# A change to a kernel

A Trainium2 kernel in Tile for eight cores. Each change is traced through the code before it is run; then its result is given, and at the end why.

## The inputs

From the reference program:

~~~python
D_MODEL = 2048
BATCH = 1
SEQ = 256
DEPTH = 1
GRID_W = 64
CTX_LEN = 256
EPS = 1e-6
M_HEADS = 8
M_HEAD_DIM = 128
M_WIDTH = M_HEADS * M_HEAD_DIM
M_CHUNK = 128
CONV_K = 5
F_BIAS_LO = 3.0
F_BIAS_HI = 6.0
A_HEADS = 8
A_HALF_DIM = 64
A_V_DIM = 2 * A_HALF_DIM
A_WIDTH = A_HEADS * A_V_DIM
Q_BLOCK = 128
ROPE_BASE = 10000.0
P_HEADS = 8
N_KEYS = 128
N_EXPERTS = N_KEYS * N_KEYS
P_KEY_DIM = 256
P_TOPK = 16
TOKEN_BLOCK = 128
IN_SIZES = (M_WIDTH, M_WIDTH, M_WIDTH, M_WIDTH, 4 * M_HEADS, A_WIDTH, A_WIDTH, A_WIDTH, D_MODEL, D_MODEL)
P_IN = sum(IN_SIZES)
GATE_OFFSET = 4 * M_WIDTH
kernel_name = 'hybrid_mlstm_diffattn_peer_dit_layer'
_drawn_inputs = setup_float32
def setup_float32(seed: int = 0) -> dict:
    key = jax.random.key(0)
    ks = jax.random.split(key, 24)
    f32 = jnp.float32
    D = D_MODEL
    def nrm(k, shape, scale):
        return jax.random.normal(k, shape, f32) * scale
    f_bias = np.zeros((P_IN,), np.float32)
    f_lin = np.linspace(F_BIAS_LO, F_BIAS_HI, M_HEADS, dtype=np.float32)
    f_bias[GATE_OFFSET + M_HEADS:GATE_OFFSET + 2 * M_HEADS] = f_lin
    f_bias[GATE_OFFSET + 3 * M_HEADS:GATE_OFFSET + 4 * M_HEADS] = f_lin
    return {
        'x': nrm(ks[0], (BATCH, SEQ, D), 1.0),
        'c': nrm(ks[1], (BATCH, D), 1.0),
        'ctx': nrm(ks[2], (BATCH, CTX_LEN, D), 1.0),
        'c_ctx': nrm(ks[3], (D,), 1.0),
        'w_mod': nrm(ks[4], (DEPTH, D, 6 * D), 0.5 * D ** -0.5),
        'b_mod': nrm(ks[5], (DEPTH, 6 * D), 0.02),
        'norm1_w': 1.0 + nrm(ks[6], (DEPTH, D), 0.02),
        'w_in': nrm(ks[7], (DEPTH, D, P_IN), D ** -0.5),
        'b_in': nrm(ks[8], (DEPTH, P_IN), 0.02) + jnp.asarray(f_bias),
        'conv_w': nrm(ks[9], (DEPTH, CONV_K, 2 * M_WIDTH), CONV_K ** -0.5),
        'conv_b': nrm(ks[10], (DEPTH, 2 * M_WIDTH), 0.02),
        'm_norm_w': 1.0 + nrm(ks[11], (DEPTH, M_HEADS, M_HEAD_DIM), 0.02),
        'lambdas': nrm(ks[12], (DEPTH, 4, A_HALF_DIM), 0.1),
        'a_norm_w': 1.0 + nrm(ks[13], (DEPTH, A_V_DIM), 0.02),
        'w_pa': nrm(ks[14], (DEPTH, M_WIDTH, D), M_WIDTH ** -0.5),
        'w_pb': nrm(ks[15], (DEPTH, A_WIDTH, D), A_WIDTH ** -0.5),
        'w_out': nrm(ks[16], (DEPTH, D, D), D ** -0.5),
        'norm2_w': 1.0 + nrm(ks[17], (DEPTH, D), 0.02),
        'w_pq': nrm(ks[18], (DEPTH, D, P_HEADS * P_KEY_DIM), D ** -0.5),
        'sub_keys': nrm(ks[19], (DEPTH, P_HEADS, 2, N_KEYS, P_KEY_DIM // 2), (P_KEY_DIM // 2) ** -0.5),
        'expert_u': nrm(ks[20], (DEPTH, N_EXPERTS, D), D ** -0.5),
        'expert_v': nrm(ks[21], (DEPTH, N_EXPERTS, D), (P_HEADS * P_TOPK) ** -0.5),
        'final_norm_w': 1.0 + nrm(ks[22], (D,), 0.02),
    }
def setup_float32(seed=0):
    import zlib
    import numpy as np
    out = dict(_drawn_inputs(seed))
    spreads = {}
    factors = {'b_mod': 3.341,
     'norm1_w': 8.0,
     'conv_b': 30.315,
     'm_norm_w': 8.0,
     'lambdas': 7.283,
     'a_norm_w': 8.0,
     'norm2_w': 8.0,
     'w_pq': 3.797,
     'sub_keys': 3.756,
     'expert_u': 4.238,
     'expert_v': 3.782,
     'final_norm_w': 7.997}
    for name, (base, spread) in spreads.items():
        noise = np.random.default_rng([zlib.crc32(name.encode()), seed]).standard_normal(out[name].shape)
        drawn = base * np.exp(spread * noise) if base else spread * noise
        out[name] = jnp.asarray(drawn.astype(out[name].dtype))
    for name, factor in factors.items():
        out[name] = (out[name] * factor).astype(out[name].dtype)
    return out
def setup_inputs():
    return {k: jnp.asarray(v).astype(jnp.bfloat16) for k, v in setup_float32(0).items()}
~~~

## The kernel

This version passes the check below. Parts that the changes do not touch are left out, as marked.

~~~python
import numpy as np
import ml_dtypes
import concourse.bass as bass
from concourse import mybir
from concourse.kernels.custom_comms.mesh import tile_mesh_allgather_device, tile_mesh_alltoall_device
F = mybir.dt.float32
B = mybir.dt.bfloat16
H = mybir.dt.float16
U32 = mybir.dt.uint32
A = mybir.ActivationFunctionType
OP = mybir.AluOpType
AX = mybir.AxisListType
G8 = [list(range(8))]
# ... lines 14 to 16 left out
def input_shard_spec():
# ... lines 18 to 22 left out
        "sub_keys": (None, ALL, None, None, None),
        "m_norm_w": (None, ALL, None),
        "expert_u": (None, ALL, None),
        "expert_v": (None, ALL, None),
# ... lines 27 to 33 stand in the diff
            c[m * 64 + 32 + j, 128 + m * 64 + j] = -1.0
            c[m * 64 + j, 128 + m * 64 + 32 + j] = 1.0
    c[:, 256:384] = p[:, None] <= p[None, :]
    c[:, 384:512] = p[:, None] >= p[None, :]
# ... lines 38 to 40 left out
    c[:, 896:898] = 1.0
    c[:, 900:902] = 1.0
    for g in range(4):
        for i in range(4):
# ... lines 45 to 55 stand in the diff
    inv = (10000.0 ** (-np.arange(0, 32, 2, dtype=np.float32) / np.float32(32))).astype(np.float32)
# ... lines 57 to 69 stand in the diff
    V, S, P, T, Q = nc.vector, nc.scalar, nc.gpsimd, nc.tensor, nc.sync
    pid = nc.partition_id()
    dbg = dbg or (lambda name, ap: None)
    ins = {k: v[(slice(None),) * len(v.shape)] for k, v in ins.items()}
    x, ctx, w_in, w_mod = ins["x"], ins["ctx"], ins["w_in"], ins["w_mod"]
    cst_b = nc.inline_tensor(_const_bf16(), name="cst_b")
    cst_f = nc.inline_tensor(_const_f32(), name="cst_f")
    KB = 1024
    R1 = 0
    R2 = 80 * KB
    R3 = 146 * KB
    ptr = {"1": R1, "2": R2, "3": R3}
    lim = {"1": R2, "2": R3, "3": 207 * KB}
    import contextlib
    with contextlib.ExitStack() as st:
        pool = st.enter_context(tc.sbuf_pool(name="sb", bufs=1))
        pp = st.enter_context(tc.psum_pool(name="pp", bufs=8))
        first = contextlib.ExitStack()
        first.enter_context(tc.manual_schedule(engines={mybir.EngineType.PE, mybir.EngineType.DVE, mybir.EngineType.Activation}))
        offs = {}
        def at(name, shape, dt, reg, over=None):
            n = int(np.prod(shape[1:])) * {F: 4, B: 2, H: 2, U32: 4}[dt]
            if over is not None:
                o, m = offs[over]
                assert n <= m, (name, over)
                return pool.tile(shape, dt, name=name, tag=name, offset=o)
            o = ptr[reg]
            ptr[reg] = o + (n + 31) // 32 * 32
            offs[name] = (o, n)
            assert ptr[reg] <= lim[reg], (name, reg, ptr[reg], lim[reg])
            return pool.tile(shape, dt, name=name, tag=name, offset=o)
        def ps():
            return pp.tile([128, 512], F, name="ps", tag="ps")
        def bc(ap, shape):
            return ap.broadcast_to(shape)
        def mm(out, l, r, start, stop, **k):
            T.matmul(out, l, r, start=start, stop=stop, **k)
        STG = ptr["3"]
        ptr["3"] += 24 * KB
# ... lines 109 to 115 left out
        def stage(name, shape, dt):
            i = stg_i[0] % 3
            stg_i[0] += 1
            return pool.tile(shape, dt, name=name, tag=name, offset=STG + i * 8 * KB)
        epsT = at("epsT", [128, 1], F, "3")
        V.memset(epsT[:], EPS)
        zeroT = at("zeroT", [128, 1], F, "3")
        V.memset(zeroT[:], 0.0)
        lnT = at("lnT", [128, 1], F, "3")
# ... lines 125 to 131 stand in the diff
            mm(wps[:], warm[:, 0:128], warm[:], True, True)
        S.preload_act_table_set("natural_log_exp_and_others")
        cc = at("cc", [128, 2, 16], B, "2")
        S.dma_start(out=cc[:, 0, :], in_=ins["c"][0].rearrange("(p k) -> p k", p=128))
# ... lines 136 to 143 stand in the diff
        Q.dma_start(out=n1row[:], in_=ins["norm1_w"][:, bass.ds(pid * 256, 256)])
        def load_mod(j, off=None):
            if off is None:
                t = stage(f"wm{j}", [128, 16, 256], B)
            else:
                t = pool.tile([128, 16, 256], B, name=f"wm{j}", tag=f"wm{j}", offset=off)
            Q.dma_start(out=t[:], in_=w_mod[0].rearrange("(p k) f -> p k f", p=128)[:, :, bass.ds(pid * 256 + 2048 * j, 256)])
            return t
        wm0 = load_mod(0)
        wm1 = load_mod(1, R1 + 62 * KB)
        cs = stage("cs", [128, 2, 2048], B)
        Q.dma_start(out=cs[:], in_=ctx[0].rearrange("(a p) f -> p a f", p=128))
        prow = at("prow", [14, 128], B, "2")
        P.dma_start(out=prow[0:5, :], in_=ins["conv_w"][0, :, bass.ds(pid * 128, 128)])
        P.dma_start(out=prow[5:6, :], in_=ins["conv_b"][:, bass.ds(pid * 128, 128)])
        P.dma_start(out=prow[6:11, :], in_=ins["conv_w"][0, :, bass.ds(pid * 128 + 1024, 128)])
        P.dma_start(out=prow[11:12, :], in_=ins["conv_b"][:, bass.ds(pid * 128 + 1024, 128)])
        P.dma_start(out=prow[12:13, :], in_=ins["m_norm_w"][0])
        P.dma_start(out=prow[13:14, :], in_=ins["a_norm_w"])
        lamt = pool.tile([128, 4, 64], B, name="lamt", tag="lamt", offset=R1 + 79 * KB)
        P.dma_start(out=lamt[:].rearrange("p a b -> p (a b)"), in_=ins["lambdas"].rearrange("o a b -> o (a b)").broadcast_to([128, 256]))
        b_in = ins["b_in"]
        brow = at("brow", [1, 1440], B, "2")
        P.dma_start(out=brow[:, 512:896].rearrange("o (a f) -> o a f", a=3), in_=b_in[:, 4128:7200].rearrange("o (a f) -> o a f", a=3)[:, :, bass.ds(pid * 128, 128)])
        P.dma_start(out=brow[:, 0:512].rearrange("o (a f) -> o a f", a=4), in_=b_in[:, 0:4096].rearrange("o (a f) -> o a f", a=4)[:, :, bass.ds(pid * 128, 128)])
        P.dma_start(out=brow[:, 896:1408].rearrange("o (a f) -> o a f", a=2), in_=b_in[:, 7200:11296].rearrange("o (a f) -> o a f", a=2)[:, :, bass.ds(pid * 256, 256)])
        P.dma_start(out=brow[:, 1408:1440], in_=b_in[:, 4096:4128])
        ident = cb[:, 0:128]
        iota = cb[:, 768:896]
# ... lines 173 to 175 left out
        S.activation(ce[:], cF[:], A.Exp, scale=-1.0)
        V.tensor_scalar(ce[:], ce[:], 1.0, None, OP.add)
        V.reciprocal(ce[:], ce[:])
        V.tensor_tensor(cF[:], cF[:], ce[:], OP.mult)
        scT = at("scT", [128, 16, 4], H, "2")
# ... lines 181 to 184 left out
        V.tensor_tensor(lo, cFv, hi, OP.subtract)
        identF = at("identF", [128, 128], F, "3")
        P.tensor_copy(identF[:], ident)
        rotF = at("rotF", [128, 128], F, "2")
        P.tensor_copy(rotF[:], cb[:, 128:256])
        identH = at("identH", [128, 128], H, "3")
        P.tensor_copy(identH[:], ident)
        TFt = at("TF", [128, 640], B, "2")
        TF = TFt[:, :]
        selF = at("selF", [128, 12], F, "2")
        P.tensor_copy(selF[:], cb[:, 904:916])
        blkF = at("blkF", [128, 128], F, "3")
        P.tensor_copy(blkF[:], cb[:, 640:768])
        mskF = at("mskF", [128, 2, 128], F, "2")
        P.tensor_scalar(mskF[:].rearrange("p a b -> p (a b)"), cb[:, 256:512], -BIG, BIG, OP.mult, OP.add)
        def rstd(out, sumsq, n, bias=None):
            S.activation(out, sumsq, A.Ln, scale=1.0 / n, bias=epsT[:])
            S.activation(out, out, A.Exp, scale=-0.5, bias=(bias or zeroT)[:])
        xT = at("xT", [128, 16, 512], F, "2")
# ... lines 204 to 214 stand in the diff
            for a in range(2):
                i = 2 * b + a
                V.tensor_scalar(dh[:, i, :], ident, rs[:, b, a:a + 1], None, OP.mult)
                V.scalar_tensor_tensor(dl[:, i, :], ident, rs[:, b, a:a + 1], dh[:, i, :], OP.mult, OP.subtract)
        def flip_part(b, src, kk, copy):
            pt = ps()
            for e in range(2):
                for a in range(2):
                    o = pt[:, 256 * e + 128 * a:256 * e + 128 * a + 128]
                    l = src[:, a, 256 * kk + 128 * e:256 * kk + 128 * e + 128]
                    mm(o, l, dh[:, 2 * b + a, :], True, False)
                    mm(o, l, dl[:, 2 * b + a, :], False, True)
            copy(xT[:, 2 * kk:2 * kk + 2, 256 * b:256 * b + 256], pt[:].rearrange("p (e t) -> p e t", e=2))
        flip_stats(0, xs)
        for kk in range(8):
            flip_part(0, xs, kk, S.copy if kk % 2 else V.tensor_copy)
        def gemv(ptile, wts, js, width):
            n = len(wts)
            parts = 256 // width
            groups = [(a, h) for a in range(n) for h in range(parts)]
            V.memset(ptile[:, 0:width], 0.0)
            for k in range(16):
                for g, (a, h) in enumerate(groups):
                    mm(ptile[32 * g:32 * g + 4, 0:width], scT[:, k, :], wts[a][:, k, width * h:width * h + width], k == 0, False, tile_position=(0, 32 * g))
            for g, (a, h) in enumerate(groups):
                mm(ptile[32 * g:32 * g + 4, 0:width], cb[0:1, 900:904], bmrow[0:1, js[a], width * h:width * h + width], False, True, tile_position=(0, 32 * g))
        pm = ps()
        gemv(pm, (wm0, wm1), (0, 1), 128)
        rows1 = pool.tile([128, 128], F, name="rows1", tag="rows1", offset=R1 + 72 * KB)
        V.tensor_copy(rows1[:], pm[:, 0:128])
        pmt = ps()
# ... lines 246 to 251 stand in the diff
        V.tensor_copy(m1[:, :, :, 1], pmS[:, 0:4].rearrange("p (c b) -> p c b", b=2))
        for ct in range(2):
            m1_ready = V.tensor_scalar(m1[:, ct, :, 0], pmS[:, 4 + 2 * ct:6 + 2 * ct], 1.0, pmS[:, 8 + ct:9 + ct], OP.add, OP.mult)
        M1 = at("M1", [128, 8, 8], F, "2")
        tile_mesh_allgather_device(tc, M1[:], m1[:].rearrange("p a b c -> p (a b c)"), "R p f -> S p R f", replica_groups=G8)
# ... lines 257 to 263 stand in the diff
            return Q.dma_start(out=t[:], in_=w_in[0].rearrange("(k p) f -> p k f", p=128)[:, :, bass.ds(pid * n + base, n)])
# ... lines 265 to 271 stand in the diff
        Q.dma_start(out=wva[:, :, 0:128], in_=w_in[0].rearrange("(k p) f -> p k f", p=128)[:, :, bass.ds(pid * 128 + 6176, 128)])
        P.tensor_copy(wva[:, :, 128:132], wg[:].rearrange("p k (j h) -> p k j h", h=8)[:, :, :, bass.ds(pid, 1)].rearrange("p k j o -> p k (j o)"))
        load_w("km", 1024, 128)
        load_w("qm", 0, 128)
        load_w("vm", 2048, 128)
        bvrow = at("bvrow", [1, 260], B, "2")
        P.tensor_copy(bvrow[:, 0:128], brow[:, 768:896])
        P.tensor_copy(bvrow[:, 128:132], brow[:, 1408:1440].rearrange("p (j h) -> p j h", h=8)[:, :, bass.ds(pid, 1)].rearrange("p j o -> p (j o)"))
        P.tensor_copy(bvrow[:, 132:260], brow[:, 256:384])
# ... lines 281 to 292 stand in the diff
                P.tensor_scalar(o, xT[:, kt, 256 * b:256 * b + 256], M1v[:, kt, b, 0:1], None, OP.mult)
# ... lines 294 to 330 stand in the diff
                for t_, (nm, ct, b, _) in zip(tl, lst):
                    w_ = wcol[nm][:, k, 128 * ct:128 * ct + 128]
                    mm(t_[:, 0:258], w_, hT[:, k, 258 * b:258 * b + 258], k == 0, False)
                    if prec:
                        mm(t_[:, 0:256], w_, hl[:, k, 256 * b:256 * b + 256], False, False)
            for t_, (_, _, _, bo) in zip(tl, lst):
                mm(t_[:, 256:258], brow[0:1, bo:bo + 128], cb[0:1, 897:899], False, True)
            return tl
        def evac(out, p_):
            V.tensor_scalar(out, p_[:, 0:256], p_[:, 256:257], p_[:, 257:258], OP.add, OP.add)
        kaT = at("kaT", [128, 512], F, "6")
        qaT = at("qaT", [128, 256], F, "6")
        raw = at("raw", [128, 2, 256], F, "6")
        def rope(dst, src):
            pr = ps()
            mm(pr[:, 0:256], rotF[:], src, True, True)
            V.tensor_tensor(dst, src, cf[:, 0:256], OP.mult)
            V.tensor_tensor(src, pr[:, 0:256], cf[:, 256:512], OP.mult)
            V.tensor_tensor(dst, dst, src, OP.add)
        def rope_rot(src):
            pr = ps()
            mm(pr[:, 0:256], rotF[:], src, True, True)
            return pr
        def rope_fin(dst, src, pr):
# ... lines 355 to 376 stand in the diff
                off = 258 * (tt // 2) + 128 * (tt % 2)
                for k in range(16):
                    mm(pt[:, 0:n], hT[:, k, off:off + 128], w_[:, k, :], k == 0, False)
                mm(pt[:, 0:n], cf[0:4, 512 + 128 * (tt // 2):640 + 128 * (tt // 2)], srow[:], False, True)
                yield tt, pt
        va = at("va", [128, 4, 128], H, "6")
        Pm = [at(f"Pm{i}", [128, 2, 512], F, "6") for i in range(2)]
        At = [at(f"At{i}", [128, 512], H, "6") for i in range(2)]
        AtT = [at(f"AtT{i}", [128, 4, 128], H, "6") for i in range(2)]
# ... lines 386 to 388 left out
        ydT = at("ydT", [128, 256], H, "6")
        ossq = at("ossq", [128, 4], F, "6")
        YD = at("YD", [128, 8, 256], H, "6")
        def att_scores(tt):
            z = zz[tt]
            for m in range(2):
                sp = ps()
                mm(sp[:], qaT[64 * m:64 * m + 64, 128 * tt:128 * tt + 128], kaT[64 * m:64 * m + 64, :], True, True)
                mx = z[:, m:m + 1]
                V.reduce_max(mx, sp[:], AX.X)
                V.tensor_scalar(mx, mx, -0.125, None, OP.mult)
                S.activation(Pm[tt][:, m, :], sp[:], A.Exp, bias=mx, scale=0.125, accum_out=z[:, 2 + m:3 + m])
            V.reciprocal(z[:, 4:6], z[:, 2:4])
            V.tensor_tensor(z[:, 5:6], z[:, 5:6], nlam[:], OP.mult)
            V.tensor_scalar(Pm[tt][:, 1, :], Pm[tt][:, 1, :], z[:, 5:6], None, OP.mult)
            V.scalar_tensor_tensor(At[tt][:], Pm[tt][:, 0, :], z[:, 4:5], Pm[tt][:, 1, :], OP.mult, OP.add)
        def att_flip(tt):
            tp = ps()
            tpH = tp[:].bitcast(H)
            for s in range(4):
                T.transpose(tpH[:, 128 * s:128 * s + 128], At[tt][:, 128 * s:128 * s + 128], identH[:])
            S.copy(AtT[tt][:].rearrange("p a b -> p (a b)"), tpH[:, 0:512])
        def att_pv(tt):
            op_ = ps()
            for s in range(4):
                mm(op_[:, 0:128], AtT[tt][:, s, :], va[:, s, :], s == 0, s == 3)
            V.tensor_copy(oU[:, tt, :], op_[:, 0:128])
            S.activation(At[tt][:, 0:128], op_[:, 0:128], A.Square, accum_out=ossq[:, tt:tt + 1])
# ... lines 417 to 420 left out
        def att_send():
            tp = ps()
            for tt in range(2):
                T.transpose(tp[:, 128 * tt:128 * tt + 128], oN[:, tt, :], identF[:])
            V.tensor_scalar(ydT[:], tp[:, 0:256], pcol[:, 13:14], None, OP.mult)
            dbg("ydT", ydT[:])
            tile_mesh_allgather_device(tc, YD[:], ydT[:], "R p f -> S p R f", replica_groups=G8)
        kp = at("kp", [128, 2, 260], H, "6")
        qp = at("qp", [128, 260], H, "6")
        vm = at("vm", [128, 4, 129], H, "6")
        gt = at("gt", [128, 4, 4], F, "2")
# ... lines 432 to 452 stand in the diff
        ig = gt[:].rearrange("p t (d q) -> p t d q", q=2)[:, :, :, 0]
        u = at("u", [128, 2, 512], F, "2", "Pm1")
        cm = at("cm", [128, 2, 512], F, "2")
# ... lines 456 to 458 left out
        offs["kqr"] = (offs["kaT"][0], 5 * KB)
        D = at("D", [128, 2, 4, 256], H, "2", "kqr")
        def ml_logs():
            V.scalar_tensor_tensor(gl[:], fg, -1.0, fg, OP.mult, OP.min)
            S.activation(gl[:], gl[:], A.Exp)
            S.activation(gl[:], gl[:], A.Ln, bias=onesF[:, 0:1])
            V.tensor_scalar(nl[:], fg, 0.0, -1.0, OP.min, OP.mult)
            V.tensor_tensor(nl[:], nl[:], gl[:], OP.add)
        gs = at("gs", [128, 4, 8], H, "2")
        def ml_cum():
            V.tensor_copy(gs[:, :, 0:2], nl[:])
            V.tensor_tensor(gs[:, :, 2:4], nl[:], gs[:, :, 0:2], OP.subtract)
            V.tensor_copy(gs[:, :, 4:6], ig)
            V.tensor_tensor(gs[:, :, 6:8], ig, gs[:, :, 4:6], OP.subtract)
            pf = ps()
            for i, tt in enumerate((2, 3, 0, 1)):
                for w in (0, 2):
                    mm(pf[:, 128 * i:512], bc(gs[:, tt, w:w + 1], [128, 128]), TF[:, 0:512 - 128 * i], i == 0 and w == 0, False)
            for i, tt in enumerate((2, 3, 0, 1)):
                for w in (4, 6):
                    mm(pf[:, 128 * i:128 * i + 128], bc(gs[:, tt, w:w + 1], [128, 128]), ident, False, i == 3 and w == 6)
            S.copy(u[:, 0, :], pf[:])
            V.tensor_tensor_scan(cm[:, 0, :], u[:, 0, :], u[:, 0, :], -BIG, OP.max, OP.max)
            pb = ps()
            for i in (3, 2, 1, 0):
                for w in (1, 3):
                    mm(pb[:, 0:128 * i + 128], bc(gs[:, i, w:w + 1], [128, 128]), TF[:, 128 + 128 * (3 - i):640], i == 3 and w == 1, False)
            for i in range(4):
                for w in (5, 7):
                    mm(pb[:, 128 * i:128 * i + 128], bc(gs[:, i, w:w + 1], [128, 128]), ident, False, i == 3 and w == 7)
            S.copy(u[:, 1, :], pb[:])
            V.tensor_tensor_scan(cm[:, 1, ::-1], u[:, 1, ::-1], u[:, 1, ::-1], -BIG, OP.max, OP.max)
        def ml_cols():
            pc = ps()
            for d in range(2):
                for j in range(4):
                    mm(pc[:, 4 * d + j:4 * d + j + 1], u[0:1, d, 128 * j:128 * j + 128], onesF[0:1, 0:1], True, True)
                for j in range(2):
                    lo_ = 256 * (1 - d) + 128 * j
                    mm(pc[:, 8 + 2 * d + j:9 + 2 * d + j], cm[0:1, d, lo_:lo_ + 128], onesF[0:1, 0:1], True, True)
            V.tensor_copy(col[:], pc[:, 0:12])
            for d in range(2):
                lo_ = 256 * (1 - d)
                V.tensor_tensor(cmd[:, d, :, :], cm[:, d, lo_:lo_ + 256].rearrange("p (a b) -> p a b", a=2), bc(mskF[:, d:d + 1, :], [128, 2, 128]), OP.add)
        def dexp(d, s, t0, n, src, ucol):
            S.activation(D[:, d, s, t0:t0 + n], src, A.Exp, bias=col[:, ucol:ucol + 1], scale=-1.0)
        def ml_decay():
# ... lines 506 to 515 left out
            V.tensor_tensor(enm[:, 0, :], col[:, 2:4], col[:, 8:10], OP.subtract)
            V.tensor_tensor(enm[:, 1, :], col[:, 4:6], col[:, 10:12], OP.subtract)
            V.tensor_tensor(enm[:], enm[:], ig[:, 0:2, :].rearrange("p t d -> p d t"), OP.subtract)
            S.activation(enm[:], enm[:], A.Exp)
# ... lines 520 to 523 left out
        hj = at("hj", [128, 128], H, "2")
        def ml_mul():
            spx, spc = ps(), ps()
            for s in range(4):
                o = (spx if s < 2 else spc)[:, 256 * (s % 2):256 * (s % 2) + 256]
                mm(o, kmT[:, 128 * s:128 * s + 128], qmT[:], True, True)
# ... lines 530 to 534 left out
        def ml_num():
            for d in range(2):
                pnd = ps()
                for tt in range(2):
                    lst = [2, 3] + ([0, 1][:tt + 1] if d == 0 else [0, 1][tt:])
                    for n_, s in enumerate(lst):
                        mm(pnd[:, 129 * tt:129 * tt + 129], D[:, d, s, 128 * tt:128 * tt + 128], vm[:, s, :], n_ == 0, n_ == len(lst) - 1)
# ... lines 542 to 544 left out
                V.reciprocal(hr[:, d, :], hr[:, d, :])
                for tt in range(2):
                    if d == 0:
                        V.tensor_scalar(hf[:, tt, :], pnd[:, 129 * tt:129 * tt + 128], hr[:, d, tt:tt + 1], None, OP.mult)
                    else:
                        V.scalar_tensor_tensor(hf[:, tt, :], pnd[:, 129 * tt:129 * tt + 128], hr[:, d, tt:tt + 1], hf[:, tt, :], OP.mult, OP.add)
            for tt in range(2):
                S.activation(hj[:], hf[:, tt, :], A.Square, accum_out=hss[:, tt:tt + 1])
# ... lines 553 to 555 left out
        zb = at("zb", [128, 256], F, "2")
        ymT = at("ymT", [128, 256], H, "2")
        offs["Pm"] = (offs["Pm0"][0], 8 * KB)
        YM = at("YM", [128, 8, 256], H, "2", "Pm0")
        def ml_send():
            tp = ps()
            for tt in range(2):
                T.transpose(tp[:, 128 * tt:128 * tt + 128], hf[:, tt, :], identF[:])
            V.scalar_tensor_tensor(ymT[:], tp[:, 0:256], pcol[:, 12:13], zb[:], OP.mult, OP.mult)
            dbg("ymT", ymT[:])
            tile_mesh_allgather_device(tc, YM[:], ymT[:], "R p f -> S p R f", replica_groups=G8)
        sg = at("sg", [128, 2, 2, 256], F, "2")
        def gate_proj(gi, nm):
# ... lines 569 to 576 stand in the diff
        att_scores(0)
        att_scores(1)
        ml_logs()
        for b, p_ in enumerate(proj((("km", 0, 0, 128), ("km", 0, 1, 128)))):
            evac(kp[:, b, 2:258], p_)
        ml_cum()
        att_flip(0)
        (p_,) = proj((("qm", 0, 0, 0),))
        evac(qp[:, 2:258], p_)
        att_pv(0)
# ... lines 587 to 592 stand in the diff
            if tt == 0:
                att_pv(1)
                att_norm()
            if tt == 1:
                conv(qmT[:], lambda j: qp[:, j:j + 256], 0, 256, 0)
# ... lines 598 to 616 stand in the diff
        wpa = at("wpa", [128, 8, 256], B, "3")
        after(Q.dma_start(out=wpa[:], in_=ins["w_pa"][0].rearrange("(r p) f -> p r f", p=128)), m1_ready)
        wpb = at("wpb", [128, 8, 256], B, "3")
        Q.dma_start(out=wpb[:], in_=ins["w_pb"][0].rearrange("(r p) f -> p r f", p=128))
        ptr["1"] = R1
        uT = [pool.tile([128, 8, 4, 32, 2], B, name=f"uT{i}", tag=f"uT{i}", offset=R1 + 4 * KB * i) for i in range(16)]
        ptr["1"] = R1 + 64 * KB
# ... lines 624 to 632 left out
        for i, nm in enumerate(("norm2_w", "final_norm_w")):
            src = ins[nm].flatten() if nm == "norm2_w" else ins[nm]
            for a in range(4):
                Q.dma_start(out=rowb[32 * a:32 * a + 32, i, :], in_=src[512 * a:512 * a + 512].unsqueeze(0).broadcast_to([32, 512]))
        skt = at("skt", [128, 2, 128], B, "3")
        Q.dma_start(out=skt[:], in_=ins["sub_keys"][0, 0].rearrange("a n d -> n a d"))
        def branch(w_, y_):
            p_ = ps()
            for ct in range(2):
                for r in range(8):
                    mm(p_[:, 256 * ct:256 * ct + 256], w_[:, r, 128 * ct:128 * ct + 128], y_[:, r, :], r == 0, r == 7)
            return p_
        pbk = branch(wpb, YD)
        ml_send()
# ... lines 647 to 655 stand in the diff
            X = pool.tile([128, 2, 2048], B, name=f"X{c}", tag=f"X{c}", offset=STG + (1 + c % 2) * 8 * KB)
            for a in range(4):
                Q.dma_start(
                    out=X[32 * a:32 * a + 32].rearrange("i e (b f) -> i e b f", b=4),
                    in_=ins["expert_u"][0, 256 * c:256 * c + 256, 512 * a:512 * a + 512].rearrange("(e b i) f -> i e b f", e=2, b=4),
                )
            return X
        def u_flip(c, X):
            for e in range(2):
                V.transpose(uT[2 * c + e][:].rearrange("p c b i q -> p (c b i q)").bitcast(U32).rearrange("p (c b i) -> p b c i", c=8, b=4), X[:, e, :].bitcast(U32))
# ... lines 666 to 668 left out
        second.close()
        third = contextlib.ExitStack()
        third.enter_context(tc.manual_schedule(engines={mybir.EngineType.PE, mybir.EngineType.DVE, mybir.EngineType.Activation}))
        xu = u_load(4)
        sgf = sg[:].rearrange("p g c t -> p g (c t)")
        mg = at("mg", [128, 2, 256], H, "3")
        V.tensor_tensor(sgf[:, 1, :], pbk[:], sgf[:, 1, :], OP.mult)
        V.tensor_tensor(sgf[:, 0, :], pa[:], sgf[:, 0, :], OP.mult)
        V.tensor_tensor(mg[:].rearrange("p c t -> p (c t)"), sgf[:, 0, :], sgf[:, 1, :], OP.add)
        dbg("mg", mg[:])
        SB = at("SB", [128, 8, 512], H, "3")
        ptr["2"] = R2
        vt = [pool.tile([128, 2048], B, name=f"v{i}", tag=f"v{i}", offset=R2 + 4 * KB * i) for i in range(16)]
        RB = pool.tile([128, 8, 512], H, name="RB", tag="RB", offset=R2 + 56 * KB)
        HR = pool.tile([128, 8, 2, 8, 32], H, name="HR", tag="HR", offset=R1 + 72 * KB)
        GA = pool.tile([128, 16, 256], B, name="GA", tag="GA", offset=STG)
        SBh = SB[:].rearrange("p s f -> p (s f)").rearrange("p (h s f) -> p h s f", h=2, s=8)
        def spread(h, po, RBh):
            for n, p_ in enumerate(po):
                o = SBh[:, h, 2 * n:2 * n + 2, :].rearrange("p s f -> p (s f)")
                (S.copy if n % 2 else V.tensor_copy)(o, p_[:])
            tile_mesh_alltoall_device(tc, RBh[:, h], SBh[:, h], replica_groups=G8)
        def gathered(h, RBh):
            py = ps()
            for r in range(8):
                mm(py[:, 0:256], identH[:], RBh[:, h, r, :], r == 0, r == 7)
# ... lines 695 to 697 left out
        for h in range(2):
            po = [ps() for _ in range(4)]
            for s in range(8):
                for ct in range(2):
                    for q in range(4):
                        c0 = 512 * q + 256 * h
                        mm(po[s // 2][32 * q:32 * q + 32, 256 * (s % 2):256 * (s % 2) + 256], mg[:, ct, 32 * s:32 * s + 32], wo[:, ct, c0:c0 + 256], ct == 0, ct == 1, tile_position=(0, 32 * q))
            spread(h, po, RB1)
        for h in range(2):
            hs = slice(256 * h, 256 * h + 256)
            V.tensor_tensor(x1[:, hs], gathered(h, RB1), MB[:, 0, hs], OP.mult)
            V.tensor_tensor(x1[:, hs], x1[:, hs], xr[:, hs], OP.add)
        dbg("x1", x1[:])
        sq = at("sq", [128, 512], H, "3")
        xss = at("xss", [128, 4], F, "3")
        def rms_rows(src, k, sq):
            S.activation(sq[:], src, A.Square, accum_out=xss[:, k:k + 1])
            pr = ps()
            mm(pr[:, 0:1], blkF[:], xss[:, k:k + 1], True, True)
            rstd(xss[:, k + 1:k + 2], pr[:, 0:1], 2048.0)
# ... lines 718 to 720 left out
        V.scalar_tensor_tensor(h2[:], x1[:], r2, MB[:, 1, :], OP.mult, OP.mult)
        ptr["4"], lim["4"] = offs["wpa"][0], offs["wpa"][0] + 8 * KB
        h2h = at("h2h", [128, 512], H, "4")
        V.tensor_tensor(h2h[:], h2[:], MB[:, 2, :], OP.add)
        h2t = at("h2t", [128, 8, 32, 2], H, "4")
        V.transpose(h2t[:].rearrange("p c t b -> p (c t b)").bitcast(U32), h2h[:].bitcast(U32))
        h2s = at("h2s", [128, 2, 8, 32], H, "4")
        hs_copy = V.tensor_copy(h2s[:].rearrange("p b c t -> p c t b"), h2t[:])
        tile_mesh_allgather_device(tc, HR[:].rearrange("p r b c t -> p r (b c t)"), h2s[:].rearrange("p b c t -> p (b c t)"), "R p f -> S p R f", replica_groups=G8)
        dbg("HR", HR[:])
# ... lines 731 to 737 left out
        third.close()
        st.enter_context(tc.manual_schedule(engines={mybir.EngineType.PE}))
# ... lines 740 to 742 left out
        tp = ps()
        tpB = tp[:].bitcast(B)
        for a in range(2):
            T.transpose(tpB[:, 128 * a:128 * a + 128], skt[:, a, :], ident)
        V.tensor_copy(skT[:].rearrange("p a n -> p (a n)"), tpB[:, 0:256])
        qh = at("qh", [128, 2, 2, 256], H, "4")
        for a in range(2):
            pq = ps()
            for k in range(16):
                mm(pq[:, 0:256], wpq[:, k // 2, k % 2, 128 * a:128 * a + 128], hk(k // 2, k % 2), k == 0, k == 15)
            S.copy(qh[:, 0, a, :], pq[:, 0:256])
            V.tensor_tensor(qh[:, 1, a, :], pq[:, 0:256], qh[:, 0, a, :], OP.subtract)
# ... lines 755 to 760 left out
        for tt in range(2):
            pS = ps()
# ... lines 763 to 784 left out
        for tt in range(2):
# ... lines 786 to 802 left out
        def ustage(lo, hi_):
            for i2 in range(lo, hi_):
# ... lines 805 to 809 left out
                g_ = S.activation(GA[:, 2 * i2:2 * i2 + 2, :].rearrange("p e t -> p (e t)"), pu[:], A.Gelu)
# ... lines 811 to 820 left out
        for tt in range(2):
            for a in range(3):
                dst = (tr[0:16, 256 * a + 128 * tt:256 * a + 128 * tt + 128] if a < 2 else tr2[0:16, 128 * tt:128 * tt + 128])
# ... lines 824 to 862 left out
        for h in range(2):
            po = [ps() for _ in range(4)]
            for i in range(16):
                for s in range(8):
                    for q in range(4):
                        c0 = 512 * q + 256 * h
# ... lines 869 to 885 left out
~~~

## The check

Each version is built for the chip and then run in the instruction-level simulator with its race detector on. The run must end, and the outputs must be finite and agree with the reference within bounds. A version can fail by a data race, a semaphore race, a deadlock, NaN or inf, wrong values, a read of memory that it has not written, or a refusal by the build. The simulator fills memory that was never written with NaN and refuses most reads of bytes that still belong to an earlier tile. Tile gives a tile its slot at its first write; tiles of one tag take their slots in the order in which the code first writes them, while other ready work may be reordered; a deadlock over slots is found when the kernel is built.

## Change 1, to the kernel above

~~~diff
--- before.py
+++ after.py
@@ -27,7 +27,7 @@
     }
 def _const_bf16():
     p = np.arange(128)
-    c = np.zeros((128, 1664), np.float32)
+    c = np.zeros((128, 1696), np.float32)
     c[:, 0:128] = np.eye(128)
     for m in range(2):
         for j in range(32):
@@ -45,11 +45,12 @@
             c[32 * g + i, 904 + 2 * g + i % 2] = 1.0
         c[32 * g, 912 + g] = 1.0
         c[32 * g + 2, 912 + g] = 1.0
+        c[g, 920 + 32 * g:952 + 32 * g] = 1.0
     c[0, 916] = 1.0
     c[0, 918] = 1.0
-    c[:, 1024:1152] = p[:, None] <= p[None, :]
-    c[:, 1152:1536] = 1.0
-    c[:, 1536:1664] = p[:, None] >= p[None, :]
+    c[:, 1056:1184] = p[:, None] <= p[None, :]
+    c[:, 1184:1568] = 1.0
+    c[:, 1568:1696] = p[:, None] >= p[None, :]
     return c.astype(ml_dtypes.bfloat16)
 def _const_f32():
     t = np.arange(256)
@@ -57,13 +58,11 @@
     ang = np.concatenate([(t // 64)[:, None].astype(np.float32) * inv, (t % 64)[:, None].astype(np.float32) * inv], axis=-1)
     cs = np.cos(ang.astype(np.float32)).T
     sn = np.sin(ang.astype(np.float32)).T
-    c = np.zeros((128, 908), np.float32)
+    c = np.zeros((128, 768), np.float32)
     c[:, 0:256] = np.tile(cs, (4, 1))
     c[:, 256:512] = np.tile(sn, (4, 1))
     c[0:2, 512:640] = 1.0
     c[2:4, 640:768] = 1.0
-    for g in range(4):
-        c[g, 780 + 32 * g:780 + 32 * g + 32] = 1.0
     return c
 def _build(tc, ins, outs, dbg=None):
     nc = tc.nc
@@ -125,7 +124,7 @@
         V.memset(lnT[:], float(np.log(0.8)))
         onesF = at("onesF", [128, 4], F, "3")
         V.memset(onesF[:], 1.0)
-        warm = pool.tile([128, 512], B, name="warm", tag="warm", offset=R1)
+        warm = pool.tile([128, 512], B, name="warm", tag="warm", offset=R1 + 78 * KB)
         V.memset(warm[:], 0.0)
         wps = ps()
         for _ in range(20):
@@ -136,8 +135,8 @@
         S.dma_start(out=cc[:, 1, :], in_=ins["c_ctx"].rearrange("(p k) -> p k", p=128))
         xs = stage("xs", [128, 2, 2048], B)
         Q.dma_start(out=xs[:], in_=x[0].rearrange("(a p) f -> p a f", p=128))
-        cb = at("cb", [128, 920], B, "3")
-        S.dma_start(out=cb[:], in_=cst_b[:, 0:920])
+        cb = at("cb", [128, 1048], B, "3")
+        S.dma_start(out=cb[:], in_=cst_b[:, 0:1048])
         bmrow = at("bmrow", [1, 6, 256], B, "2")
         Q.dma_start(out=bmrow[:], in_=ins["b_mod"].rearrange("o (j f) -> o j f", j=6)[:, :, bass.ds(pid * 256, 256)])
         n1row = at("n1row", [1, 256], B, "2")
@@ -204,11 +203,11 @@
         ptr["6"], lim["6"] = offs["xT"][0], offs["xT"][0] + 32 * KB
         ss = at("ss", [128, 2, 2], F, "2")
         rs = at("rs", [128, 2, 2], F, "2")
-        dh = pool.tile([128, 4, 128], B, name="dh", tag="dh", offset=R1 + 70 * KB)
-        dl = pool.tile([128, 4, 128], B, name="dl", tag="dl", offset=R1 + 71 * KB)
+        dh = pool.tile([128, 4, 128], B, name="dh", tag="dh", offset=R1 + 30 * KB)
+        dl = pool.tile([128, 4, 128], B, name="dl", tag="dl", offset=R1 + 31 * KB)
         def flip_stats(b, src):
-            j1 = pool.tile([128, 2048], B, name=f"ja{b}", tag=f"ja{b}", offset=R1 + (46 + 8 * b) * KB)
-            j2 = pool.tile([128, 2048], B, name=f"jb{b}", tag=f"jb{b}", offset=R1 + (50 + 8 * b) * KB)
+            j1 = pool.tile([128, 2048], B, name=f"ja{b}", tag=f"ja{b}", offset=R1 + (32 + 38 * b) * KB)
+            j2 = pool.tile([128, 2048], B, name=f"jb{b}", tag=f"jb{b}", offset=R1 + (36 + 38 * b) * KB)
             S.activation(j1[:], src[:, 0, :], A.Square, accum_out=ss[:, b, 0:1])
             V.scalar_tensor_tensor(j2[:], src[:, 1, :], 1.0, src[:, 1, :], OP.mult, OP.mult, accum_out=ss[:, b, 1:2])
             rstd(rs[:, b, :], ss[:, b, :], 2048.0)
@@ -246,6 +245,9 @@
         mm(pmt[:, 0:8], rows1[:, :], selF[:, 0:8], True, True)
         for ct in range(2):
             mm(pmt[:, 8 + ct:9 + ct], n1row[0:1, 128 * ct:128 * ct + 128], cb[0:1, 896:897], True, True)
+        wps = ps()
+        for _ in range(10):
+            mm(wps[:], warm[:, 0:128], warm[:], True, True)
         pmS = at("pmS", [128, 10], F, "2")
         V.tensor_copy(pmS[:], pmt[:, 0:10])
         m1 = at("m1", [128, 2, 2, 2], F, "2")
@@ -257,7 +259,7 @@
         M1v = M1[:].rearrange("p r (a b c) -> p (r a) b c", a=2, b=2)
         dbg("M1", M1[:])
         wcol = {}
-        cf = at("cf", [128, 908], F, "2")
+        cf = at("cf", [128, 768], F, "2")
         def load_w(nm, base, n):
             t = at("w_" + nm, [128, 16, n], B, "1")
             wcol[nm] = t
@@ -265,7 +267,7 @@
         load_w("ka", 5152, 128)
         after(load_w("qa", 4128, 128), m1_ready)
         after(P.dma_start(out=cf[:], in_=cst_f[:, :]), m1_ready)
-        P.dma_start(out=TFt[:], in_=cst_b[:, 1024:1664])
+        P.dma_start(out=TFt[:], in_=cst_b[:, 1056:1696])
         wg = at("wg", [128, 16, 32], B, "1")
         after(Q.dma_start(out=wg[:], in_=w_in[0].rearrange("(k p) f -> p k f", p=128)[:, :, 4096:4128]), m1_ready)
         wva = at("wva", [128, 16, 132], B, "1")
@@ -281,12 +283,14 @@
         load_w("zm", 3072, 128)
         load_w("ga", 7200, 256)
         load_w("gb", 9248, 256)
+        flip_stats(1, cs)
         hT = at("hT", [128, 16, 516], H, "1")
         hl = at("hl", [128, 16, 512], H, "1")
         hTv = hT[:].rearrange("p k (b f) -> p k b f", b=2)
-        flip_stats(1, cs)
         V.tensor_copy(hTv[:, :, :, 256], M1v[:, :, :, 1])
         V.tensor_tensor(hTv[:, :, :, 257], M1v[:, :, :, 1], hTv[:, :, :, 256], OP.subtract)
+        shc = at("shc", [128, 16, 4], H, "2")
+        P.tensor_copy(shc[:].rearrange("p k (b f) -> p k b f", b=2), hTv[:, :, :, 256:258])
         def scale(b, kt):
             o = hT[:, kt, 258 * b:258 * b + 256]
             if b and kt % 2:
@@ -294,37 +298,6 @@
             else:
                 S.activation(o, xT[:, kt, 256 * b:256 * b + 256], A.Copy, scale=M1v[:, kt, b, 0:1])
             V.scalar_tensor_tensor(hl[:, kt, 256 * b:256 * b + 256], xT[:, kt, 256 * b:256 * b + 256], M1v[:, kt, b, 0:1], o, OP.mult, OP.subtract)
-        for kk in range(8):
-            flip_part(1, cs, kk, S.copy)
-            scale(0, 2 * kk)
-            scale(0, 2 * kk + 1)
-        for kt in range(16):
-            scale(1, kt)
-        shc = at("shc", [128, 16, 4], H, "2")
-        P.tensor_copy(shc[:].rearrange("p k (b f) -> p k b f", b=2), hTv[:, :, :, 256:258])
-        pc0 = ps()
-        mm(pc0[:, 0:14], prow[:, :], cb[0:14, 0:14], True, True)
-        pcol = at("pcol", [128, 14], F, "2")
-        V.tensor_copy(pcol[:], pc0[:, 0:14])
-        ncb = at("ncb", [128, 2], F, "2")
-        cdg = at("cdg", [128, 10, 128], H, "2")
-        dbg("hT", hT[:])
-        V.tensor_scalar(ncb[:, 0:1], pcol[:, 5:6], -1.0, None, OP.mult)
-        V.tensor_scalar(ncb[:, 1:2], pcol[:, 11:12], -1.0, None, OP.mult)
-        for j in range(10):
-            jj = j if j < 5 else j + 1
-            V.tensor_scalar(cdg[:, j, :], ident, pcol[:, jj:jj + 1], None, OP.mult)
-        lamp = pool.tile([128, 2, 64], F, name="lamp", tag="lamp", offset=R1 + 79 * KB + 512)
-        V.tensor_tensor(lamp[:], lamt[:].rearrange("p (a b) c -> p a b c", b=2)[:, :, 0, :], lamt[:].rearrange("p (a b) c -> p a b c", b=2)[:, :, 1, :], OP.mult)
-        lam2 = at("lam2", [128, 2], F, "2")
-        V.tensor_reduce(lam2[:], lamp[:], AX.X, OP.add)
-        S.activation(lam2[:], lam2[:], A.Exp)
-        nlam = at("nlam", [128, 1], F, "2")
-        V.tensor_scalar(nlam[:], lam2[:, 0:1], lam2[:, 1:2], 0.2, OP.subtract, OP.add)
-        V.tensor_scalar(nlam[:], nlam[:], -1.0, None, OP.mult)
-        first.close()
-        second = contextlib.ExitStack()
-        second.enter_context(tc.manual_schedule(engines={mybir.EngineType.PE}))
         def proj(lst, prec=False):
             tl = [ps() for _ in lst]
             for k in range(16):
@@ -355,22 +328,36 @@
             V.tensor_tensor(dst, src, cf[:, 0:256], OP.mult)
             V.tensor_tensor(src, pr[:, 0:256], cf[:, 256:512], OP.mult)
             V.tensor_tensor(dst, dst, src, OP.add)
-        pk0, pq0 = proj((("ka", 0, 0, 640), ("qa", 0, 0, 512)), True)
+        def proj_step(t_, w, ct, b, bo, k, prec):
+            w_ = wcol[w][:, k, 128 * ct:128 * ct + 128]
+            mm(t_[:, 0:258], w_, hT[:, k, 258 * b:258 * b + 258], k == 0, False)
+            if prec:
+                mm(t_[:, 0:256], w_, hl[:, k, 256 * b:256 * b + 256], False, False)
+            if k == 15:
+                mm(t_[:, 256:258], brow[0:1, bo:bo + 128], cb[0:1, 897:899], False, True)
+        pk0 = ps()
+        for kk in range(8):
+            scale(0, 2 * kk)
+            scale(0, 2 * kk + 1)
+            flip_part(1, cs, kk, S.copy)
+            for k in (2 * kk, 2 * kk + 1):
+                proj_step(pk0, "ka", 0, 0, 640, k, True)
+        for kt in range(16):
+            scale(1, kt)
+        first.close()
+        second = contextlib.ExitStack()
+        second.enter_context(tc.manual_schedule(engines={mybir.EngineType.PE}))
+        (pq0,) = proj((("qa", 0, 0, 512),), True)
         evac(raw[:, 0, :], pk0)
         evac(raw[:, 1, :], pq0)
         (pk1,) = proj((("ka", 0, 1, 640),), True)
-        pr0, pr1 = rope_rot(raw[:, 0, :]), rope_rot(raw[:, 1, :])
-        rope_fin(kaT[:, 0:256], raw[:, 0, :], pr0)
-        rope_fin(qaT[:], raw[:, 1, :], pr1)
         evac(kaT[:, 256:512], pk1)
-        dbg("qaT", qaT[:])
-        dbg("kaT", kaT[:])
         def vproj(w_, n, boff, nm):
             psr = ps()
             for k in range(16):
                 mm(psr[0:4, 0:n], shc[:, k, :], w_[:, k, :], k == 0, False)
             mm(psr[0:4, 0:n], cb[0:1, 916:920], bvrow[0:1, boff:boff + n], False, True)
-            srow = at("srow" + nm, [4, n], F, "6")
+            srow = at("srow" + nm, [4, n], F, "2")
             V.tensor_copy(srow[:], psr[0:4, 0:n])
             for tt in range(4):
                 pt = ps()
@@ -432,21 +419,25 @@
         kmT = at("kmT", [128, 512], H, "2")
         qmT = at("qmT", [128, 256], H, "2")
         th = at("th", [128, 512], F, "6")
+        cx = at("cx", [128, 512], F, "6")
         P.memset(kp[:], 0.0)
         P.memset(qp[:], 0.0)
         P.memset(vm[:, :, 128:129], 1.0)
-        def sigm(dst, src):
-            S.activation(dst, src, A.Exp, scale=-1.0)
-            V.tensor_scalar(dst, dst, 1.0, None, OP.add)
-            V.reciprocal(dst, dst)
+        def sigm(dst, tmp):
+            S.activation(tmp, dst, A.Abs)
+            S.activation(tmp, tmp, A.Exp, scale=-1.0)
+            S.activation(tmp, tmp, A.Ln, bias=onesF[:, 0:1])
+            V.scalar_tensor_tensor(tmp, dst, 0.0, tmp, OP.min, OP.subtract)
+            return tmp
         def conv(dst, srcf, c0, n, ci):
             pcv = ps()
             for j in range(5):
                 mm(pcv[:, 0:n], cdg[:, 5 * ci + j, :], srcf(j), j == 0, j == 4)
-            S.activation(th[:, 0:n], pcv[:, 0:n], A.Exp, bias=ncb[:, ci:ci + 1], scale=-1.0)
-            V.tensor_scalar(th[:, 0:n], th[:, 0:n], 1.0, None, OP.add)
-            V.reciprocal(th[:, 0:n], th[:, 0:n])
-            V.scalar_tensor_tensor(dst, pcv[:, 0:n], pcol[:, c0 + 5:c0 + 6], th[:, 0:n], OP.add, OP.mult)
+            x_ = cx[:, 0:n]
+            S.activation(x_, pcv[:, 0:n], A.Identity, bias=pcol[:, c0 + 5:c0 + 6])
+            t_ = sigm(x_, th[:, 0:n])
+            S.activation(t_, t_, A.Exp)
+            V.tensor_tensor(dst, x_, t_, OP.mult)
         gl = at("gl", [128, 4, 2], F, "2")
         nl = at("nl", [128, 4, 2], F, "2")
         fg = gt[:].rearrange("p t (d q) -> p t d q", q=2)[:, :, :, 1]
@@ -569,8 +560,30 @@
             for ct in range(2):
                 (p_,) = proj(((nm, ct, 0, 896 + 256 * gi + 128 * ct),))
                 evac(sg[:, gi, ct, :], p_)
-            sigm(sg[:, gi, :, :], sg[:, gi, :, :])
+            g_ = sg[:, gi, :, :].rearrange("p c t -> p (c t)")
+            S.activation(g_, sigm(g_, th[:]), A.Exp)
+        pc0 = ps()
+        mm(pc0[:, 0:14], prow[:, :], cb[0:14, 0:14], True, True)
+        pcol = at("pcol", [128, 14], F, "2")
+        V.tensor_copy(pcol[:], pc0[:, 0:14])
+        cdg = at("cdg", [128, 10, 128], H, "2")
+        dbg("hT", hT[:])
+        for j in range(10):
+            jj = j if j < 5 else j + 1
+            V.tensor_scalar(cdg[:, j, :], ident, pcol[:, jj:jj + 1], None, OP.mult)
+        lamp = pool.tile([128, 2, 64], F, name="lamp", tag="lamp", offset=R1 + 79 * KB + 512)
+        V.tensor_tensor(lamp[:], lamt[:].rearrange("p (a b) c -> p a b c", b=2)[:, :, 0, :], lamt[:].rearrange("p (a b) c -> p a b c", b=2)[:, :, 1, :], OP.mult)
+        lam2 = at("lam2", [128, 2], F, "2")
+        V.tensor_reduce(lam2[:], lamp[:], AX.X, OP.add)
+        S.activation(lam2[:], lam2[:], A.Exp)
+        nlam = at("nlam", [128, 1], F, "2")
+        V.tensor_scalar(nlam[:], lam2[:, 0:1], lam2[:, 1:2], 0.2, OP.subtract, OP.add)
+        V.tensor_scalar(nlam[:], nlam[:], -1.0, None, OP.mult)
         for tt, pt in vproj(wva, 132, 0, "a"):
+            if tt == 0:
+                pr0, pr1 = rope_rot(raw[:, 0, :]), rope_rot(raw[:, 1, :])
+                rope_fin(kaT[:, 0:256], raw[:, 0, :], pr0)
+                rope_fin(qaT[:], raw[:, 1, :], pr1)
             V.tensor_copy(gt[:, tt, :], pt[:, 128:132])
             S.copy(va[:, tt, :], pt[:, 0:128])
         dbg("gt", gt[:])
@@ -587,6 +600,17 @@
         att_flip(1)
         ml_cols()
         ml_decay()
+        pm2 = ps()
+        gemv(pm2, [load_mod(2), load_mod(4), load_mod(3), load_mod(5, R1)], (2, 4, 3, 5), 256)
+        rows2 = pool.tile([128, 256], F, name="rows2", tag="rows2", offset=R1 + 18 * KB)
+        V.tensor_copy(rows2[:], pm2[:, 0:256])
+        pm3 = ps()
+        mm(pm3[0:4, 0:256], selF[:, 8:12], rows2[:], True, True)
+        m2 = pool.tile([4, 2, 256], H, name="m2", tag="m2", offset=R1 + 19 * KB)
+        V.tensor_copy(m2[:, 0, :], pm3[0:4, 0:256])
+        V.tensor_tensor(m2[:, 1, :], pm3[0:4, 0:256], m2[:, 0, :], OP.subtract)
+        M2 = pool.tile([4, 8, 2, 256], H, name="M2", tag="M2", offset=R1 + 8 * KB)
+        tile_mesh_allgather_device(tc, M2[:].rearrange("p r a f -> p r (a f)"), m2[:].rearrange("p a f -> p (a f)"), "R p f -> S p R f", replica_groups=G8)
         conv(kmT[:], lambda j: kp[:, :, j:j + 256], 6, 512, 1)
         for tt, pt in vproj(wcol["vm"], 128, 132, "m"):
             S.copy(vm[:, tt, 0:128], pt[:, 0:128])
@@ -598,19 +622,8 @@
         att_send()
         (p_,) = proj((("zm", 0, 0, 384),))
         evac(zb[:], p_)
-        sigm(zb[:], zb[:])
+        S.activation(zb[:], sigm(zb[:], th[:, 0:256]), A.Exp)
         ml_mul()
-        pm2 = ps()
-        gemv(pm2, [load_mod(2), load_mod(4), load_mod(3), load_mod(5, R1)], (2, 4, 3, 5), 256)
-        rows2 = at("rows2", [128, 256], F, "2", "cdg")
-        V.tensor_copy(rows2[:], pm2[:, 0:256])
-        pm3 = ps()
-        mm(pm3[0:4, 0:256], selF[:, 8:12], rows2[:], True, True)
-        offs["cdg2"] = (offs["cdg"][0] + KB, KB)
-        m2 = at("m2", [4, 256], F, "2", "cdg2")
-        V.tensor_copy(m2[:], pm3[0:4, 0:256])
-        M2 = pool.tile([4, 8, 256], F, name="M2", tag="M2", offset=R1 + 8 * KB)
-        tile_mesh_allgather_device(tc, M2[:], m2[:], "R p f -> S p R f", replica_groups=G8)
         gate_proj(0, "ga")
         ml_num()
         gate_proj(1, "gb")
@@ -647,9 +660,10 @@
         MB = at("MB", [128, 4, 512], F, "3")
         for g in range(4):
             pr = ps()
-            for q in range(4):
-                mm(pr[32 * q:32 * q + 32, :], cf[0:4, 780 + 32 * g:812 + 32 * g], M2[:, 2 * q:2 * q + 2, :].rearrange("p r f -> p (r f)"), True, True, tile_position=(0, 32 * q))
-            V.tensor_copy(MB[:, g, :], pr[:])
+            for w in range(2):
+                for q in range(4):
+                    mm(pr[32 * q:32 * q + 32, :], cb[0:4, 920 + 32 * g:952 + 32 * g], M2[:, 2 * q:2 * q + 2, w, :], w == 0, w == 1, tile_position=(0, 32 * q))
+            (V.tensor_copy if g == 1 else S.copy)(MB[:, g, :], pr[:])
         V.scalar_tensor_tensor(MB[:, 1, :], MB[:, 1, :], 1.0, rowb[:, 0, :], OP.add, OP.mult)
         dbg("MB", MB[:])
         def u_load(c):
~~~

### Trace

1. The hunks in order:
 - `_const_bf16`: widened to 1696, new selector columns 920..1047, TF block moved to 1056..1695.
 - `_const_f32`: cut to 768 columns.
 - `warm`: moved to R1+78K.
 - `cb`: 1048 columns.
 - `dh`/`dl`: at R1+30K and R1+31K; `ja`/`jb` at 32K/36K (b=0) and 70K/74K (b=1).
 - Ten warm matmuls after `pmt`.
 - `cf` resized, the TF load moved to its new columns; `flip_stats(1, cs)` and `shc` moved up.
 - Flip loop merged with the `ka` projection (`proj_step`); the pcol/cdg/lambda block moved down; `ncb` dropped; rope delayed.
 - `srow` moved from region 6 to 2; new `cx` in 6.
 - `sigm`/`conv` rebuilt on log-sigmoid; the gate and `zb` callers follow.
 - Modulation gemv moved up; `rows2`, `m2`, `M2` in R1, `m2` and `M2` now fp16 hi/lo.
 - `MB` built from two accumulating matmuls.

2. Constants. `c[g, 920 + 32 * g:952 + 32 * g] = 1.0` stands in the g loop: g=0 fills 920..951 of row 0, g=3 fills 1016..1047 of row 3. `cst_b[:, 0:1048]` carries all of it. 1056+640=1696 agrees with `TFt`; inside it, 128 + 384 + 128 columns are as before. `cf` [128,768] equals `cst_f`, and `vproj` reads at most column 767. The only printed reader of column 780 on was the `MB` matmul, now on `cb`. Closed.

3. Region 1 map in bytes: ka 0, qa 4096, wg 8192, wva 9216, km 13440, qm 17536, vm 21632, zm 25728, ga 29824, gb 38016, hT 46208, hl 62720, end 79104. `warm` is 79872..80895, `lamt` 80896..81407, `lamp` 81408..81919. `warm` meets none of these, so the second warm burst still reads its zeros. That burst writes a fresh `ps()` nobody reads, like the first.

4. Does `dh` (30720..31743) or `dl` (to 32767) collide with `w_ga` (29824..38015)? Yes in address, and `load_w("ga")` stands before `flip_stats(1, cs)`, which writes `dh[:, 2:4]`, and before `flip_part(1, ...)`, which reads it. `dh` got its slot in `flip_stats(0, xs)`, so the first write of `w_ga` must wait for the release of `dh`, after its last accessor, `flip_part(1, cs, 7, ...)`. Is that a cycle? That flip needs `cs`, loaded long before, PE order, and ACT copies. The projections between the flips read ka, hT, hl. None needs ga, gb or a later Q load, even if Q keeps program order. The ga load is late only; its reader `gate_proj(0, "ga")` is far below. No cycle.

5. `hl` (62720..79103) covers wm1 (63488..71679), rows1 (73728..74239) and ja1/jb1 (71680..79871). All accessors of those come before `scale(0, 0)`: gemv, the `pmt` matmuls, and `flip_stats(1, cs)`. ja1 itself waits for rows1, last read by `pmt`. ja0/jb0 (32768..40959) lie under ga/gb and end in `flip_stats(0, xs)`. With dh outside hl, the first hl write no longer waits for the flips, which the merged loop requires. Closed.

6. Merged loop. Trip kk=0: scale 0 and 1 write hT/hl columns of batch 0; flip 0 fills one bank; `proj_step` k=0 opens pk0 with start over 258 columns, then adds hl over 256. Trip 4: k=8, 9, no start. Trip 7: k=15 adds `brow[0:1, 640:768]` into 256:258 with stop. hT columns 256 and 257 were written by V before. The flips use other banks, so their start flags clear no bits of pk0. ACT order per trip is scale, scale, copy: scale reads batch 0 of xT, done earlier, and the copy waits on flip matmuls ahead of that trip's projection. Slots: pk0 holds one of eight and the flip tiles drain by ACT. No deadlock. `raw` over xT waits for `scale(1, 15)`, whose engines do not wait for raw.

7. Space. Region 6: kaT 2048, qaT 1024, raw 2048, va 1024, Pm 8192, At 2048, AtT 2048, ydT 512, ossq 32, YD 4096, kp 1056, qp 544, vm 1056, th 2048, cx 2048 = 29824. Lines 386 to 388 are left out; zz, oU and oN by their uses are about 2112, giving 31936 of 32768. Region 2 grows by srow 544+512 less cf 576 and ncb 32, that is 448. The printed sizes plus those inferred for hidden tiles come to about 65.5K of 67584 bytes; small hidden tiles remain unsummed. No overflow shows.

8. Moved reads. pcol, cdg and nlam are now written before the `vproj(wva...)` loop; their readers conv, att_scores, att_send and ml_send are called after. `lamt` is untouched until then. rope runs at tt=0, before `att_scores(0)`, and `D` over kaT/raw is first written in `ml_decay`. `kaT[:, 256:512]` comes from pk1 earlier. Closed.

9. `sigm`: tmp=|x|, exp(-tmp), ln(1+·), then min(x,0)-tmp is log-sigmoid; the caller's Exp gives the sigmoid. Ln's argument lies in (1,2], so no inf or NaN. `conv`: x_ = pcv + bias, dst = x_·sigmoid, same function as before. Shapes: g_ [128,512] with th [128,512]; zb with th[:, 0:256]. Per the Trainium skill (ScalarE: Activation LUTs), abs and identity are cheap functions present in every set. Reuse of th and cx is ordered by tile dependencies.

10. Early gemv. The load at R1 covers ka and qa, last read by pk1 and pq0. rows2 (18432..19455) and m2 (19456..20479) lie in w_qm, projected before `ml_cols()`. M2 (8192..16383) covers wg, wva and part of km, all consumed earlier. Stage slots 0, 1, 2 held xs, wm0, cs, all finished. `M2` is [4,8,2,256] H = 8192 bytes; the gather sees [4,8,512] against m2's [4,512]. All cores run the same collective order. uT comes after the MB reads in code and waits for M2's release.

11. `MB`. `M2[:, 2 * q:2 * q + 2, w, :]` is [4,2,256] into [32,512]. Is a 3-D moving operand against a 2-D output legal? `conv` already streams `kp[:, :, j:j + 256]` into `pcv[:, 0:512]`. bf16 against fp16 occurs in `branch`. w=0 starts all four quadrants, then w=1 adds. The Trainium skill (PSUM) says a start clears the bank only over the quadrants written, so q=1's start leaves q=0's sum alone. hi+lo keeps about 22 bits. `S.copy` reads fp32 PSUM, and the g=1 update follows its `V.tensor_copy` in dependency order.

12. Weighing. No fault was found. The riskiest access is dh under `w_ga`; it closes because `flip_part(1, cs, kk, S.copy)` keeps dh unreleased and depends on nothing behind that load. Residual risk is region 2's unsummed tiles. The forecast is a pass.

Verdict before the run: it passes the check (chance of passing: 82 in 100).

### Result

The version passed the check.

## Why change 1 passed

A near version deadlocked:

~~~text
concourse.bass_interp.DeadlockException: Deadlock detected!
Tile rows2_1124 (needed by I-1125, InstTensorCopy from kernel.py::606) is waiting for a slot of tag 'rows2' (without tag= or offset=, a tile's tag is its name) of pool 'sb' (bufs=1); live tiles on the bytes of that tag's free slots: cdg_736.
Tile uT2_1441 (needed by I-1559, InstStreamTranspose from kernel.py::680) is waiting for a slot of tag 'uT2' (without tag= or offset=, a tile's tag is its name) of pool 'sb' (bufs=1); live tiles on the bytes of that tag's free slots: M2_1131.
[cut]
~~~

From that version to this one:

~~~diff
--- before.py
+++ after.py
@@ -603,10 +603,9 @@
         pm2 = ps()
         gemv(pm2, [load_mod(2), load_mod(4), load_mod(3), load_mod(5, R1)], (2, 4, 3, 5), 256)
-        rows2 = at("rows2", [128, 256], F, "2", "cdg")
+        rows2 = pool.tile([128, 256], F, name="rows2", tag="rows2", offset=R1 + 18 * KB)
         V.tensor_copy(rows2[:], pm2[:, 0:256])
         pm3 = ps()
         mm(pm3[0:4, 0:256], selF[:, 8:12], rows2[:], True, True)
-        offs["cdg2"] = (offs["cdg"][0] + KB, KB)
-        m2 = at("m2", [4, 2, 256], H, "2", "cdg2")
+        m2 = pool.tile([4, 2, 256], H, name="m2", tag="m2", offset=R1 + 19 * KB)
         V.tensor_copy(m2[:, 0, :], pm3[0:4, 0:256])
         V.tensor_tensor(m2[:, 1, :], pm3[0:4, 0:256], m2[:, 0, :], OP.subtract)
~~~

The easiest break was the place of `rows2` and `m2`. The modulation gemv now runs before `conv(kmT[:], ...)`, and `conv` reads `cdg[:, 5 * ci + j, :]` on TensorE, whose schedule there is manual. In the near version `rows2` sat on the bytes of `cdg`. Its `V.tensor_copy(rows2[:], pm2[:, 0:256])` needed `cdg` released, so it waited for the later convs. The matmul `mm(pm3[0:4, 0:256], selF[:, 8:12], rows2[:], ...)` stands in TensorE order ahead of those convs and waited for `rows2`. That is the circle behind "rows2 ... live tiles on the bytes ... cdg_736". The `uT2` line naming `M2_1131` fits as a consequence: `M2` stays live while its chain is stuck.

In the passing version `offset=R1 + 18 * KB` and `offset=R1 + 19 * KB` put both tiles on bytes 18432 to 20479, inside `w_qm` (17536 to 21631). The last printed reader of `w_qm` is `proj((("qm", 0, 0, 0),))`, issued before the gemv, so the slot comes free without anything queued behind.

In the kernel before the change, `cdg` was safe to share because the gemv followed `ml_mul()`, after both convs. The rule, that a tile waits for its slot until the earlier tile is released, comes from the message.

On a chip. No chip run of this version is shown, and a pass in the simulator leaves that open.

The trace in hindsight. The forecast was right. Step 10 decided it: it placed `rows2` and `m2` in `w_qm`, already projected, though it did not consider why sharing `cdg` would fail once the gemv precedes `conv`. Step 4 closes the `dh` under `w_ga` wait correctly, but step 12 ranked that as the riskiest access, while the near version broke at the slot of `rows2`. One detail is inexact: in step 9 the argument of Ln lies in [1,2], because in fp32 1 + exp(-|x|) rounds to exactly 1 for large |x|; Ln then gives 0, so the step still holds. Step 7 rested on inferred sizes for left-out tiles; the pass settles that region 2 fits. Step 10's plain release order for `M2` under `uT` is settled by the build as well.

To carry over. When a block is moved earlier on an engine with a manual schedule, check every tile it places on another tile's bytes: the last reader of the old tile must not wait for the block, as it does when it is issued behind it on the same engine.
